# A change to a kernel

A Trainium2 kernel in Tile. Each change is traced through the code before it is run; then its result is given, and at the end why.

## The inputs

From the reference program:

~~~python
D_MODEL = 1024
BATCH = 1
SEQ = 512
DEPTH = 1
GRID_W = 64
CTX_LEN = 256
HEAD_DIM = 64
ATTN_HEADS = 8
ATTN_KV_HEADS = 2
GQA_GROUP = ATTN_HEADS // ATTN_KV_HEADS
RET_HEADS = 8
ATTN_WIDTH = ATTN_HEADS * HEAD_DIM
KV_WIDTH = ATTN_KV_HEADS * HEAD_DIM
RET_WIDTH = RET_HEADS * HEAD_DIM
MIX_WIDTH = ATTN_WIDTH + RET_WIDTH
IN_PROJ_WIDTH = ATTN_WIDTH + 2 * KV_WIDTH + 4 * RET_WIDTH
SPLITS = (ATTN_WIDTH, ATTN_WIDTH + KV_WIDTH, ATTN_WIDTH + 2 * KV_WIDTH,
          ATTN_WIDTH + 2 * KV_WIDTH + RET_WIDTH, ATTN_WIDTH + 2 * KV_WIDTH + 2 * RET_WIDTH,
          ATTN_WIDTH + 2 * KV_WIDTH + 3 * RET_WIDTH)
FFN_HIDDEN = -(-8 * D_MODEL // (3 * 256)) * 256
N_MOD = 6
QBLOCK = 128
RET_CHUNK = 128
ROPE_BASE = 10000.0
ATTN_SCALE = HEAD_DIM ** -0.5
EPS = 1e-6
N_MIXERS = 2
N_HY_LAYERS = (DEPTH + N_MIXERS - 1) // N_MIXERS
N_ML_LAYERS = DEPTH // N_MIXERS
SHORT_W = 3
HY_EMB_BANDS = 16
HY_EMB_DIM = 1 + 2 * HY_EMB_BANDS
HY_FILTER_WIDTH = 64
ML_HEADS = 4
def setup_inputs(seed=0):
    out = dict(first_inputs(seed))
    for name, value in second_inputs(seed + 1).items():
        if name != "x":
            out[name + "_2"] = value
    return out
def setup_inputs(seed=0):
    import zlib
    import numpy as np
    out = dict(_drawn_inputs(seed))
    spreads = {}
    factors = {'g_post_mix': 3.685,
     'g_pre_ffn': 2.929,
     'g_post_ffn': 3.753,
     'q_norm_g': 8.0,
     'k_norm_g': 8.0,
     'mod_b_2': 3.708,
     'norm_g_2': 8.0,
     'final_g_2': 19.845,
     'hy_b_in_2': 8.0,
     'hy_sc_b_2': 8.0,
     'hy_f_b1_2': 8.0,
     'hy_f_b2_2': 8.0,
     'hy_f_b3_2': 7.363,
     'hy_freq_2': 8.0,
     'hy_b_out_2': 200.0,
     'ffn_conv_b_2': 58.98}
    for name, (base, spread) in spreads.items():
        noise = np.random.default_rng([zlib.crc32(name.encode()), seed]).standard_normal(out[name].shape)
        drawn = base * np.exp(spread * noise) if base else spread * noise
        out[name] = jnp.asarray(drawn.astype(out[name].dtype))
    for name, factor in factors.items():
        out[name] = (out[name] * factor).astype(out[name].dtype)
    return out
~~~

## The kernel

This version passes the check below. Parts that the changes do not touch are left out, as marked.

~~~python
import math
from contextlib import ExitStack
import numpy as np
import concourse.bass as bass
from concourse import mybir
from concourse.masks import make_identity
F32 = mybir.dt.float32
F32R = mybir.dt.float32r
AF = mybir.ActivationFunctionType
ALU = mybir.AluOpType
AX = mybir.AxisListType
PSUM = bass.MemoryType.PSUM
DRAM = bass.MemoryType.DRAM
D = 1024
N = 512
NCTX = 256
KD = 8
FH = 2816
EPS = 1e-6
C1 = 6.28125
C2 = 2.0 * math.pi - C1
MAGIC = 12582912.0
PI_LO = 3.1415925
NT4 = 28
NT2 = 12
PARTS1 = ((0, 6), (6, 11))
PARTS2 = ((0, 6), (6, 11))
def build(ctx, tc, d):
    nc = tc.nc
    V, A, G, PE = nc.vector, nc.scalar, nc.gpsimd, nc.tensor
    uid = [0]
    def nm(s):
        uid[0] += 1
        return f"{s}_{uid[0]}"
    const = ctx.enter_context(tc.tile_pool(name="const", bufs=1))
    tmp = ctx.enter_context(tc.tile_pool(name="tmp", bufs=2))
    dram = ctx.enter_context(tc.tile_pool(name="dram", bufs=1, space=DRAM))
    psp = ctx.enter_context(tc.tile_pool(name="psp", bufs=2, space=PSUM))
    def t4(shape, dt=F32):
        return tmp.tile(shape, dt, tag="t4", name=nm("t4"), bufs=NT4)
    def t2(shape, dt=F32):
        return tmp.tile(shape, dt, tag="t2", name=nm("t2"), bufs=NT2)
    def sm(shape, dt=F32):
        return tmp.tile(shape, dt, tag="sm", name=nm("sm"), bufs=12)
    def pa2():
        return psp.tile([128, 2, 512], F32, tag="pa", name=nm("pa"), bufs=2)
    def pb():
        return psp.tile([128, 512], F32, tag="pb", name=nm("pb"), bufs=3)
    def pg():
        return psp.tile([128, 512], F32, tag="pg", name=nm("pg"), bufs=1)
    def f(ap):
        return ap.bitcast(F32)
    def split(hi, lo, src):
        A.activation(hi, src, AF.Copy)
        V.tensor_tensor(lo, src, f(hi), op=ALU.subtract)
    def wload(view, shape, own=True):
        raw = tmp.tile(shape, F32, tag="raw", name=nm("raw"), bufs=4)
        nc.sync.dma_start(out=raw, in_=view)
        if own:
            hi = tmp.tile(shape, F32R, tag="hi", name=nm("hi"), bufs=4)
            lo = tmp.tile(shape, F32R, tag="lo", name=nm("lo"), bufs=4)
        else:
            hi, lo = t4(shape, F32R), t4(shape, F32R)
        split(hi, lo, raw)
        return hi, lo
    def mm3(ps, pairs, start=True, stop=True):
        ops = ([(a, c) for a, b, c, e in pairs] + [(a, e) for a, b, c, e in pairs]
               + [(b, c) for a, b, c, e in pairs])
        for i, (l, r) in enumerate(ops):
            PE.matmul(ps, l, r, start=start and i == 0, stop=stop and i == len(ops) - 1)
    def bcl(a, n):
        return a.rearrange("p (m o) -> p m o", o=1).to_broadcast([a.shape[0], a.shape[1], n])
    def hchunks(n):
        his, los = [], []
        for _ in range(n):
            a = t4([128, 2, 512], F32R)
            his.append(a[:, 0])
            los.append(a[:, 1])
        return his, los
    ident = const.tile([128, 128], F32, name="ident")
    make_identity(nc, ident)
    mhalf = const.tile([128, 8], F32, name="mhalf")
    G.memset(mhalf, -0.5)
    def rstd(out, ms):
        G.tensor_scalar(out, ms, 1.0, EPS, op0=ALU.mult, op1=ALU.add)
        G.tensor_tensor(out, out, mhalf[:, :out.shape[-1]], op=ALU.pow)
    tabs = {}
    def load_tabs(i0, i1):
        raws = {}
        for i in range(i0, i1):
            raws[i] = t2([128, 4, 128])
            nc.sync.dma_start(out=raws[i], in_=d["k_tab"][:, 4 * i:4 * i + 4])
        return raws
    def split_tabs(raws):
        for i, raw in raws.items():
            hl = t4([128, 2, 4, 128], F32R)
            split(hl[:, 0], hl[:, 1], raw)
            tabs[i] = hl
    def tb(i):
        return tabs[i // 4][:, 0, i % 4], tabs[i // 4][:, 1, i % 4]
    def load_tok(src, eng=None):
        t = t4([128, 1024])
        (eng or nc.sync).dma_start(out=t, in_=src)
        return t
    vrows = t2([128, 4, 128])
    nc.sync.dma_start(out=vrows, in_=d["p_rows"].rearrange("(b p) e -> p b e", p=128))
    cols = const.tile([128, 512], F32, name="cols")
    pcol = pb()
    for b in range(4):
        PE.transpose(pcol[:, 128 * b:128 * b + 128], vrows[:, b], ident)
    V.tensor_copy(cols, pcol)
    def col(key, i=0, w=1):
        return cols[:, _ROWS[key] + i:_ROWS[key] + i + w]
    fpar = t4([128, 708])
    for h in range(2):
        nc.sync.dma_start(out=fpar[64 * h:64 * h + 64], in_=d["p_filter"])
    sel12 = const.tile([12, 12, 32], F32, name="sel12")
    V.tensor_copy(sel12, ident[:12, :12].rearrange("p (a o) -> p a o", o=1).to_broadcast([12, 12, 32]))
    selr = const.tile([128, 4, 128], F32, name="selr")
    V.tensor_copy(selr, ident[:, 0:128:32].rearrange("p (a o) -> p a o", o=1).to_broadcast([128, 4, 128]))
    cm = const.tile([128, 2, 8, 32], F32, name="cm")
    V.memset(cm, 0.0)
    csl = const.tile([128, 24], F32, name="csl")
    A.activation(csl, cols[:, 0:24], AF.Silu)
    V.tensor_copy(cm[:, 0, :, 0], csl[:, 0:8])
    V.tensor_copy(cm[:, 0, :, 1], csl[:, 8:16])
    V.tensor_copy(cm[:, 1, :, 0], csl[:, 16:24])
    modc = const.tile([128, 2, 48], F32, name="modc")
    modcc = const.tile([128, 16], F32, name="modcc")
    mrow = {}
    def mod_round(blk, r):
        w = d["w_mod"] if blk == 0 else d["mod_w_2"]
        br = t2([12, 512])
        nc.sync.dma_start(out=br, in_=d["b_mod"] if blk == 0 else d["mod_b_2"])
        ps = pg()
        for k in range(8):
            raws = []
            for h in range(2):
                if blk + r == 0 and k >= 6:
                    raw = t4([128, 1024])
                else:
                    tag = ("raw", "hi", "lo")[k % 3] if blk + r == 0 else "raw"
                    raw = tmp.tile([128, 1024], F32, tag=tag, name=nm("raw"), bufs=4)
                nc.sync.dma_start(out=raw, in_=w[128 * k:128 * k + 128, 2048 * r + 1024 * h:2048 * r + 1024 * h + 1024])
                raws.append(raw)
            for g in range(4):
                PE.matmul(ps[32 * g:32 * g + 32], cm[:, blk, k], raws[g // 2][:, 512 * (g % 2):512 * (g % 2) + 512],
                          start=k == 0, stop=False, tile_position=(0, 32 * g))
            yield
        for g in range(4):
            PE.matmul(ps[32 * g:32 * g + 32], sel12[:, 4 * r + g], br, start=False, stop=True,
                      tile_position=(0, 32 * g))
        ms = tmp.tile([128, 512], F32, tag="ms", name=nm("ms"), bufs=4)
        V.tensor_copy(ms, ps)
        pt = pg()
        for q in range(4):
            PE.transpose(pt[:, 128 * q:128 * q + 128], ms[:, 128 * q:128 * q + 128], ident)
        src = pt.rearrange("p (q g e) -> p g q e", q=4, g=4)
        V.tensor_copy(modc[:, blk, 16 * r:16 * r + 16].rearrange("p (g q) -> p g q", g=4), src[:, :, :, 0])
        if blk == 0 and r == 0:
            V.tensor_copy(modcc.rearrange("p (g q) -> p g q", g=4), src[:, :, :, 1])
        mrow[blk, r] = ms
        yield
    def make_gate(blk, r, g0, gpost):
        dst = t4([128, 1024])
        for h in range(2):
            pg = pb()
            PE.matmul(pg, selr[:, g0 + h], mrow[blk, r], start=True, stop=True)
            o = slice(512 * h, 512 * h + 512)
            if gpost is None:
                A.activation(dst[:, o], pg, AF.Copy)
            else:
                V.tensor_tensor(dst[:, o], pg, gpost[:, o], op=ALU.mult)
        return dst
    scol = const.tile([128, 5, 8], F32, name="scol")
    def make_scale(i, sc, gk, g0=0):
        V.scalar_tensor_tensor(scol[:, i], sc, 1.0, col(gk, g0, 8), op0=ALU.add, op1=ALU.mult)
    wor = []
    def load_wor(ch2):
        t = t4([128, 2, 512])
        for h in range(2):
            src = d["hy_f_wout_2"].rearrange("k (w n) -> k w n", w=2)[:, :, 512 * ch2:512 * ch2 + 512]
            nc.sync.dma_start(out=t[64 * h:64 * h + 64], in_=src)
        wor.append(t)
    first = mod_round(0, 0)
    next(first)
    load_wor(0)
    negt = const.tile([128, 4], F32, name="negt")
    nc.sync.dma_start(out=negt, in_=d["k_negt"])
    delta = t4([128, 1024])
    nc.sync.dma_start(out=delta, in_=d["k_delta"].partition_broadcast(128))
    next(first)
    raws = load_tabs(0, 3)
    for _ in range(6):
        next(first)
    tok_in = {}
    for name, n in (("ctx", 2), ("x", 4)):
        for t in range(n):
            tok_in[name, t] = load_tok(d[name][128 * t:128 * t + 128])
    load_wor(1)
    fbt = fpar[:, 192:196]
    hcur = None
    for l in range(3):
        ps = pb()[:, 0:256]
        for h in range(2):
            p = slice(64 * h, 64 * h + 64)
            if l == 0:
                q = slice(64 * h, 64 * h + 33)
                PE.matmul(ps[p], fpar[q, 0:64], fpar[q, 196 + 256 * h:452 + 256 * h], start=True, stop=True,
                          tile_position=(64 * h, 64 * h))
            else:
                PE.matmul(ps[p], fpar[p, 64 * l:64 * l + 64], hcur[p], start=True, stop=True,
                          tile_position=(64 * h, 64 * h))
# ... lines 214 to 216 left out
        V.tensor_scalar(kq, u, 1.0 / (2.0 * math.pi), MAGIC, op0=ALU.mult, op1=ALU.add)
        V.tensor_scalar(kq, kq, MAGIC, None, op0=ALU.subtract)
        for cst in (C1, C2):
            V.scalar_tensor_tensor(u, kq, -cst, u, op0=ALU.mult, op1=ALU.add)
# ... lines 221 to 231 left out
    kspec = dram.tile([128, 4, 4, 2, 256], F32, name="kspec")
    ones = const.tile([128, 32], F32, name="ones")
    V.memset(ones, 1.0)
    FC = [0, 1, 2, 3]
    FCN = {2: 4, 3: 5}
    FS = [6, 7, 8, 9]
    FSN = {2: 10, 3: 11}
    def fwd_terms(part, name):
        base, neg = (FC, FCN) if part == 0 else (FS, FSN)
        r0 = 0 if name[0] == "P" else 1
        r1 = r0 + 2
        return [(base[r0], r0), (neg[r1] if name[1:] else base[r1], r1)]
    sinv = const.tile([128, 8], F32, name="sinv")
    f_ab, f_in = {}, {}
    def filter_in(q):
        wo = t4([128, 2, 2, 256], F32R)
        split(wo[:, 0], wo[:, 1], wor[q // 2][:, :, 256 * (q % 2):256 * (q % 2) + 256])
        win_ = t4([128, 4, 256])
        for r in range(4):
            A.activation(win_[:, r], delta[:, 256 * q:256 * q + 256], AF.Exp, scale=negt[:, r:r + 1])
        f_in[q] = wo, win_
# ... lines 253 to 262 left out
                            win_[:, r:r + 1].to_broadcast([128, 2, 256]), op=ALU.mult)
            if r == 0:
                V.memset(hv[0:1, 1], 0.0)
            hvs.append(hv)
        for r in range(4):
            sa = t2([128, 2, 256])
            for i, op in enumerate((ALU.add, ALU.subtract)):
                G.tensor_tensor(sa[:, i], hvs[r][:, 0], hvs[r][:, 1], op=op)
            sas.append(sa)
        for r in range(4):
            hl = t4([128, 2, 2, 256], F32R)
            split(hl[:, 0], hl[:, 1], sas[r])
            ab.append(hl)
        for r in range(4):
            av_ = t2([128, 512])
            A.activation(av_, hvs[r].rearrange("p w e -> p (w e)"), AF.Abs)
            avs.append(av_)
        ps = pb()
        for c in range(2):
            for n in range(8):
                PE.matmul(ps[:, 32 * c:32 * c + 32], avs[n // 2][:, 256 * (n % 2) + 128 * c:256 * (n % 2) + 128 * c + 128],
                          ones, start=n == 0, stop=n == 7)
        V.reciprocal(sinv[:, 2 * q:2 * q + 2], ps[:, 0:64:32])
        f_ab[q] = ab
    def filter_dft(q):
        ab = f_ab.pop(q)
        kb = [t4([128, 2, 2, 256]) for _ in range(2)]
        def tr(ps, part, tpart, name):
            mm3(ps, [(tb(ti)[0], tb(ti)[1], ab[r][:, 0, part], ab[r][:, 1, part]) for ti, r in fwd_terms(tpart, name)])
        for i, (pn_, qn_) in enumerate((("P", "Q"), ("P'", "Q'"))):
            ps = pa2()
            for part in range(2):
                o = slice(256 * part, 256 * part + 256)
                tr(ps[:, 0, o], part, part, pn_)
                tr(ps[:, 1, o], part, part if i == 0 else 1 - part, qn_)
            qs_ = t2([128, 512])
            if i == 0:
                A.activation(qs_, ps[:, 1], AF.Copy)
            else:
                A.activation(qs_[:, 0:256], ps[:, 1, 0:256], AF.Copy)
                A.activation(qs_[:, 256:512], ps[:, 1, 256:512], AF.Copy, scale=-1.0)
            for n, op in enumerate((ALU.add, ALU.subtract)):
                V.tensor_tensor(kb[n][:, i].rearrange("p a e -> p (a e)"), ps[:, 0], qs_, op=op)
        for n in range(2):
            nc.sync.dma_start(out=kspec[:, q, 2 * n:2 * n + 2], in_=kb[n])
    for _ in first:
        pass
    make_scale(0, modc[:, 0, 8:16], "g_pre_mix")
    make_scale(1, modcc[:, 8:16], "g_pre_mix")
    def fillers1():
        yield from mod_round(0, 1)
        yield from mod_round(0, 2)
        make_scale(2, modc[:, 0, 32:40], "g_pre_ffn")
    def fillers2():
        for r in range(3):
            yield from mod_round(1, r)
        make_scale(3, modc[:, 1, 8:16], "norm_g", 0)
        make_scale(4, modc[:, 1, 32:40], "norm_g", 8)
    filler = [fillers1(), fillers2()]
    def fill(i, n=1):
        for _ in range(n):
            next(filler[i], None)
    class NormT:
        def __init__(self, scale, bias, hi, lo):
            self.scale, self.bias, self.hi, self.lo, self.xh = scale, bias, hi, lo, {}
        def tile(self, t, src, keep=True):
            ss = sm([128, 2])
            xn = t4([128, 1024]) if keep else src
            junk = tmp.tile([128, 1024], F32, tag="junk", name=nm("junk"), bufs=1)
            A.activation(junk, src, AF.Square, scale=1.0 / 32, accum_out=ss[:, 0:1])
            rstd(ss[:, 1:2], ss[:, 0:1])
            V.tensor_scalar(xn, src, ss[:, 1:2], None, op0=ALU.mult)
            self.xh[t] = xn
        def pair(self, t):
            scale, bias = self.scale, self.bias
            o = slice(128 * (t - 1), 128 * (t - 1) + 256)
            for c0 in range(0, 8, 2):
                ps = pb()
                for c in range(c0, c0 + 2):
                    for u in range(2):
                        p0 = 256 * (c - c0) + 128 * u
                        PE.transpose(ps[:, p0:p0 + 128], self.xh[t - 1 + u][:, 128 * c:128 * c + 128], ident)
                hf = t2([128, 512])
                for c in range(c0, c0 + 2):
                    pc = ps[:, 256 * (c - c0):256 * (c - c0) + 256]
                    hc = hf[:, 256 * (c - c0):256 * (c - c0) + 256]
                    A.activation(self.hi[c][:, o], pc, AF.Identity, bias=bias[:, c:c + 1], scale=scale[:, c:c + 1])
                    V.tensor_scalar(hc, pc, scale[:, c:c + 1], bias[:, c:c + 1], op0=ALU.mult, op1=ALU.add)
                    eng = G if c0 % 4 == 2 else V
                    eng.tensor_tensor(self.lo[c][:, o], hc, f(self.hi[c][:, o]), op=ALU.subtract)
    c_hi, c_lo = [], []
    for _ in range(4):
        t = t4([128, 2, 2, 256], F32R)
        c_hi += [t[:, 0, i] for i in range(2)]
        c_lo += [t[:, 1, i] for i in range(2)]
    split_tabs(raws)
    filter_in(0)
    for q in range(5):
        if q < 3:
            filter_in(q + 1)
        if q < 4:
            filter_taps(q)
        if q > 0:
            filter_dft(q - 1)
    ntc = NormT(scol[:, 1], modcc[:, 0:8], c_hi, c_lo)
    for t in range(2):
        ntc.tile(t, tok_in["ctx", t], keep=False)
    h_hi, h_lo = hchunks(8)
    nt = NormT(scol[:, 0], modc[:, 0, 0:8], h_hi, h_lo)
    for t in range(4):
        nt.tile(t, tok_in["x", t], keep=False)
# ... lines 374 to 378 left out
    pbc = const.tile([128, 144], F32, name="pbc")
# ... lines 380 to 386 left out
    rpos = const.tile([128, 4], F32, name="rpos")
    nc.sync.dma_start(out=rpos, in_=d["k_rpos"])
    lg = const.tile([128, 2, 8], F32, name="lg")
    A.activation(lg, pbc[:, 128:144].rearrange("p (a e) -> p a e", a=2), AF.Exp)
    V.tensor_scalar(lg, lg, -1.0, None, op0=ALU.mult)
    qdec = const.tile([128, 8, 2], F32, name="qdec")
    kdec = const.tile([128, 8, 2], F32, name="kdec")
    for i in range(2):
        A.activation(qdec[:, :, i], lg[:, i], AF.Exp, scale=rpos[:, i:i + 1])
        A.activation(kdec[:, :, i], lg[:, i], AF.Exp, scale=rpos[:, 2 + i:3 + i])
    V.tensor_scalar(kdec, kdec, 0.125, None, op0=ALU.mult)
    cdec = const.tile([128, 8], F32, name="cdec")
    for i in range(2):
# ... lines 400 to 411 left out
    def proj(c0, w, toks):
        out = {}
        big = [pa2(), pa2()]
        for t in toks:
            out[t] = pb() if t in ("c0", "c1") else big[t // 2][:, t % 2]
        ks = 1024 // w
        for k0 in range(0, 8, ks):
            wh, wl = wload(win[:, k0:k0 + ks, c0:c0 + w], [128, ks, w])
            for t in toks:
                xh, xl, u = (c_hi, c_lo, int(t[1])) if t in ("c0", "c1") else (h_hi, h_lo, t)
                s = slice(128 * u, 128 * u + 128)
                mm3(out[t][:, :w], [(xh[k0 + k][:, s], xl[k0 + k][:, s], wh[:, k], wl[:, k]) for k in range(ks)],
                    start=k0 == 0, stop=k0 + ks == 8)
        return out
    def rope_apply(out, src, cosb, sinb, nh):
        s3 = src.rearrange("p (h e) -> p h e", h=nh)
        bc = lambda a: a.rearrange("p (o e) -> p o e", o=1).to_broadcast([128, nh, 64])
        a = t2([128, nh, 64])
        b = t2([128, nh, 64])
        V.tensor_tensor(a, s3, bc(cosb), op=ALU.mult)
        V.tensor_tensor(b, s3, bc(sinb), op=ALU.mult)
        G.tensor_tensor(out[:, :, 0:32], a[:, :, 0:32], b[:, :, 32:64], op=ALU.subtract)
        G.tensor_tensor(out[:, :, 32:64], b[:, :, 0:32], a[:, :, 32:64], op=ALU.add)
    def T4(dst, src_of, eng=None):
        pt = pb()
        for c in range(4):
            PE.transpose(pt[:, 128 * c:128 * c + 128], src_of(c), ident)
        A.activation(dst, pt.rearrange("p (c e) -> p c e", c=4), AF.Copy)
    ALLT = ["c0", "c1", 0, 1, 2, 3]
    vr = [t4([128, 2, 512]) for _ in range(2)]
    vrc = t4([128, 2, 512])
    vch = lambda k: vrc[:, int(k[1])] if k in ("c0", "c1") else vr[k // 2][:, k % 2]
    pv = proj(1792, 512, ALLT)
    for t in ALLT:
        A.activation(vch(t), pv[t], AF.Copy)
    kT = [t4([128, 4, 256]) for _ in range(2)]
    st = [t4([128, 2, 512]) for _ in range(2)]
    stn = lambda n: st[n // 2][:, n % 2]
    pk = proj(1280, 512, ["c0", "c1", 0, 3, 1, 2])
    kfb = {}
    cur = [None]
    def state_step(s, cf, cb):
        ps = pb()
# ... lines 455 to 465 left out
        if s < 4:
# ... lines 467 to 469 left out
            A.activation(stn(4 - s)[64:128], cur[0][64:128], AF.Copy)
        else:
            V.tensor_tensor(stn(3)[0:64], dec[0:64], ps[0:64], op=ALU.add)
            V.tensor_tensor(stn(0)[64:128], dec[64:128], ps[64:128], op=ALU.add)
    for ta, tb_, steps in (("c0", "c1", (0, 1)), (0, 3, (2,)), (1, 2, (3, 4))):
        for t in (ta, tb_):
            ps = pk[t]
            kfb[t] = t4([128, 8, 2, 64])
            if t in ("c0", "c1"):
                for i in range(2):
                    V.tensor_tensor(kfb[t][:, :, i], ps.rearrange("p (h e) -> p h e", h=8), bcl(kdec[:, :, i], 64), op=ALU.mult)
            else:
                kn = t2([128, 8, 64])
                rope_apply(kn, ps, rope[:, 0, t], rope[:, 1, t], 8)
                for i in range(2):
                    G.tensor_tensor(kfb[t][:, :, i], kn, bcl(kdec[:, :, i], 64), op=ALU.mult)
                T4(kT[t // 2][:, :, 128 * (t % 2):128 * (t % 2) + 128],
                   lambda c: kn[:, 2 * c:2 * c + 2].rearrange("p h e -> p (h e)"))
        for i, s in enumerate(steps):
            state_step(s, ta if i == 0 else tb_, tb_ if i == 0 else ta)
    pq = proj(768, 512, [0, 1, 2, 3])
    qn, qT, qfT = {}, {}, {}
    for t in range(4):
        qn_ = t2([128, 8, 64])
        rope_apply(qn_, pq[t], rope[:, 0, t], rope[:, 1, t], 8)
        qT[t] = t2([128, 4, 128])
        T4(qT[t], lambda c: qn_[:, 2 * c:2 * c + 2].rearrange("p h e -> p (h e)"))
        qfb = t4([128, 8, 2, 64])
        for i in range(2):
            G.tensor_tensor(qfb[:, :, i], qn_, bcl(qdec[:, :, i], 64), op=ALU.mult)
        qfT[t] = t4([128, 8, 128])
        for hh in range(2):
            T4(qfT[t][:, 4 * hh:4 * hh + 4], lambda c: qfb[:, 4 * hh + c].rearrange("p i e -> p (i e)"))
    rhl = [t4([128, 2, 4, 128], F32R) for _ in range(4)]
    r_hi = [lambda t, c=c: rhl[t][:, 0, c] for c in range(4)]
    r_lo = [lambda t, c=c: rhl[t][:, 1, c] for c in range(4)]
    pg_ = proj(2304, 512, [0, 1, 2, 3])
    sgate = [t4([128, 2, 512]) for _ in range(2)]
# ... lines 508 to 510 left out
    def r_score(t):
        am = t4([128, 8, 128])
        for hh in range(2):
            pt = pb()
            for c in range(4):
                p0 = 64 * hh
                PE.matmul(pt[:, 128 * c:128 * c + 128], kT[t // 2][p0:p0 + 64, c, 128 * (t % 2):128 * (t % 2) + 128],
                          qT[t][p0:p0 + 64, c], start=True, stop=True)
            V.tensor_tensor(am[:, hh:8:2], pt.rearrange("p (c e) -> p c e", c=4), mask[:, hh:8:2], op=ALU.mult)
        ams[t] = am
    def r_out(t):
        po = pb()
        for h in range(8):
            s = slice(64 * h, 64 * h + 64)
            PE.matmul(po[:, s], ams[t][:, h], vr[t // 2][:, t % 2, s], start=True, stop=False)
            PE.matmul(po[:, s], qfT[t][:, h], stn(t)[:, s], start=False, stop=True)
        o3 = po.rearrange("p (h e) -> p h e", h=8)
        mu = sm([128, 3, 8])
        V.tensor_reduce(mu[:, 0], o3, axis=AX.X, op=ALU.add)
        V.tensor_scalar(mu[:, 0], mu[:, 0], 1.0 / 64, None, op0=ALU.mult)
        oc = t2([128, 8, 64])
        V.tensor_tensor(oc, o3, bcl(mu[:, 0], 64), op=ALU.subtract)
        sq = t2([128, 8, 64])
        A.activation(sq, oc, AF.Square, scale=0.125)
        V.tensor_reduce(mu[:, 1], sq, axis=AX.X, op=ALU.add)
        rstd(mu[:, 2], mu[:, 1])
        sg = sgate[t // 2][:, t % 2]
        G.tensor_tensor(oc, oc, bcl(mu[:, 2], 64), op=ALU.mult)
        V.tensor_tensor(sg, sg, oc.rearrange("p h e -> p (h e)"), op=ALU.mult)
    def r_trans(t):
        sg = sgate[t // 2][:, t % 2]
        pt = pb()
        for c in range(4):
            PE.transpose(pt[:, 128 * c:128 * c + 128], sg[:, 128 * c:128 * c + 128], ident)
        hl = rhl[t]
        p3 = pt.rearrange("p (c e) -> p c e", c=4)
        A.activation(hl[:, 0], p3, AF.Copy)
        V.tensor_tensor(hl[:, 1], p3, f(hl[:, 0]), op=ALU.subtract)
    akT = [[t4([128, 2, 384], F32R) for _ in range(2)] for _ in range(2)]
    av = [t4([128, 3, 2, 128], F32R) for _ in range(2)]
    pkv = proj(512, 256, ALLT)
    def akv(t):
        ps = pkv[ALLT[t]]
        ss = sm([128, 2, 2])
        sq = t2([128, 128])
        A.activation(sq, ps[:, 0:128], AF.Square, scale=0.125)
        V.tensor_reduce(ss[:, 0], sq.rearrange("p (h e) -> p h e", h=2), axis=AX.X, op=ALU.add)
        rstd(ss[:, 1], ss[:, 0])
        kn = t2([128, 2, 64])
        if t < 2:
            V.tensor_tensor(kn, ps[:, 0:128].rearrange("p (h e) -> p h e", h=2),
                            qkg[:, 1].rearrange("p (o e) -> p o e", o=1).to_broadcast([128, 2, 64]), op=ALU.mult)
        else:
            rope_apply(kn, ps[:, 0:128], ropeg[:, 1, 0, t - 2], ropeg[:, 1, 1, t - 2], 2)
        kf = t2([128, 2, 64])
        V.tensor_tensor(kf, kn, bcl(ss[:, 1], 64), op=ALU.mult)
        kk = t2([128, 2, 2, 2, 64], F32R)
        A.activation(kk[:, :, 0], kf.rearrange("p h (o e) -> p h o e", o=1).to_broadcast([128, 2, 2, 64]), AF.Copy)
        for i in range(2):
            V.tensor_tensor(kk[:, :, 1, i], kf, f(kk[:, :, 0, 0]), op=ALU.subtract)
        pt = pb()
        for g in range(2):
            for l in range(2):
                o = 256 * g + 128 * l
                PE.transpose(pt[:, o:o + 128], f(kk[:, g, l]).rearrange("p i e -> p (i e)"), ident)
        for g in range(2):
            A.activation(akT[g][t // 3][:, :, 128 * (t % 3):128 * (t % 3) + 128],
                         pt[:, 256 * g:256 * g + 256].rearrange("p (l e) -> p l e", l=2), AF.Copy)
        vps = ps[:, 128:256].rearrange("p (h e) -> p h e", h=2)
        va = av[t // 3][:, t % 3]
        A.activation(va[:, :, 0:64], vps, AF.Copy)
        V.tensor_tensor(va[:, :, 64:128], vps, f(va[:, :, 0:64]), op=ALU.subtract)
    r_score(0)
    r_out(0)
    r_score(1)
    for t in range(6):
        akv(t)
        if t == 1:
            r_out(1)
            r_score(2)
        if t == 3:
            r_trans(0)
            r_out(2)
            r_score(3)
        fill(0)
    aqT = [t4([128, 2, 512], F32R) for _ in range(4)]
    paq = proj(0, 512, [0, 1, 2, 3])
    def aq(t):
        ps = paq[t]
        ss = sm([128, 2, 8])
        sq = t2([128, 512])
        A.activation(sq, ps, AF.Square, scale=0.125)
        V.tensor_reduce(ss[:, 0], sq.rearrange("p (h e) -> p h e", h=8), axis=AX.X, op=ALU.add)
        rstd(ss[:, 1], ss[:, 0])
        qn_ = t2([128, 8, 64])
        rope_apply(qn_, ps, ropeg[:, 0, 0, t], ropeg[:, 0, 1, t], 8)
        qf = t2([128, 8, 64])
        V.tensor_tensor(qf, qn_, bcl(ss[:, 1], 64), op=ALU.mult)
        qs = t4([128, 8, 128], F32R)
        A.activation(qs[:, :, 0:64], qf, AF.Copy)
        V.tensor_tensor(qs[:, :, 64:128], qf, f(qs[:, :, 0:64]), op=ALU.subtract)
        for hh in range(2):
            pt = pb()
            for c in range(4):
                PE.transpose(pt[:, 128 * c:128 * c + 128], f(qs[:, 4 * hh + c]), ident)
            for c2 in range(2):
                A.activation(aqT[2 * hh + c2][:, :, 128 * t:128 * t + 128],
                             pt[:, 256 * c2:256 * c2 + 256].rearrange("p (c e) -> p c e", c=2), AF.Copy)
    aq(0)
    r_trans(1)
    r_out(3)
    aq(1)
    r_trans(2)
    aq(2)
    r_trans(3)
    aq(3)
    def rowvec(key):
        t = t4([128, 1024])
        nc.sync.dma_start(out=t, in_=d[key].partition_broadcast(128))
        return t
    m_hi, m_lo = hchunks(4)
    att = {}
    steps = [(h, qh, u) for h in range(8) for qh in range(2) for u in range(2)]
    pns, pTs = {}, {}
    def a_score(h, qh, u):
        g, t = h // 4, 2 * qh + u
        s2 = pa2()
        for kh in range(2):
            for l in range(2):
                PE.matmul(s2[:, kh, 0:384], aqT[h // 2][:, h % 2, 128 * t:128 * t + 128], akT[g][kh][:, l],
                          start=l == 0, stop=l == 1)
        mx = sm([128, 4])
        V.tensor_reduce(mx[:, 0:1], s2[:, :, 0:384], axis=AX.XY, op=ALU.max)
        V.tensor_scalar(mx[:, 1:2], mx[:, 0:1], -0.125, None, op0=ALU.mult)
        pn = t4([128, 2, 384])
        A.activation(pn, s2[:, :, 0:384], AF.Exp, bias=mx[:, 1:2], scale=0.125, accum_out=mx[:, 2:3])
        V.reciprocal(mx[:, 3:4], mx[:, 2:3])
        G.tensor_scalar(pn, pn, mx[:, 3:4], 1.0, op0=ALU.mult, op1=ALU.mult)
        pns[h, qh, u] = pn
    def a_trans(h, qh, u):
        if u == 0:
            pTs[h, qh] = [[t4([128, 3, 256], F32R) for _ in range(2)] for _ in range(2)]
        pT = pTs[h, qh]
        pn = pns.pop((h, qh, u))
        for kh in range(2):
            pt = pb()
            for c in range(3):
                PE.transpose(pt[:, 128 * c:128 * c + 128], pn[:, kh, 128 * c:128 * c + 128], ident)
            p3 = pt[:, :384].rearrange("p (c e) -> p c e", c=3)
            o = slice(128 * u, 128 * u + 128)
            A.activation(pT[kh][0][:, :, o], p3, AF.Copy)
            V.tensor_tensor(pT[kh][1][:, :, o], p3, f(pT[kh][0][:, :, o]), op=ALU.subtract)
    def a_out(h, qh):
        pT = pTs.pop((h, qh))
        if h % 2 == 0 and qh == 0:
            att[h // 2] = t2([128, 512])
        po = pb()[:, 0:256]
        n = 0
        for i in range(2):
            for kc in range(6):
                PE.matmul(po, av[kc // 3][:, kc % 3, h // 4], pT[kc // 3][i][:, kc % 3], start=n == 0, stop=n == 11)
                n += 1
        lo = t2([64, 256])
        A.activation(lo, po[64:128], AF.Copy)
        V.tensor_tensor(att[h // 2][64 * (h % 2):64 * (h % 2) + 64, 256 * qh:256 * qh + 256], po[0:64], lo, op=ALU.add)
        if h % 2 == 1 and qh == 1:
            split(m_hi[h // 2], m_lo[h // 2], att.pop(h // 2))
    LAG = 2
    for i in range(len(steps) + LAG + 1):
        if i < len(steps):
            a_score(*steps[i])
        if 0 <= i - LAG < len(steps):
            a_trans(*steps[i - LAG])
        if i - LAG - 1 >= 0 and steps[i - LAG - 1][2] == 1:
            a_out(*steps[i - LAG - 1][:2])
        if i % 2 == 1:
            fill(0)
    fill(0, 99)
    def at(a, t):
        return a(t) if callable(a) else a[:, 128 * t:128 * t + 128]
    def out_mm(ps, w, hi, lo, k0, t, nk):
        mm3(ps, [(at(hi[k0 + k], t), at(lo[k0 + k], t), w[0][:, k], w[1][:, k]) for k in range(2)],
            start=k0 == 0, stop=k0 + 2 == nk)
    def out_load(view, k, hf):
        return wload(view[:, k:k + 2, 512 * hf:512 * hf + 512], [128, 2, 512])
    def out_part(view, hi, lo, nk, n0, finish):
        for hf in range(2):
            big = pa2()
            po = [big[:, 0], big[:, 1]]
            if hf == 0:
                big = pa2()
                po += [big[:, 0], big[:, 1]]
            else:
                po += [pb(), pb()]
            for k0 in range(0, nk, 2):
                w = out_load(view, n0 + k0, hf)
                for t in range(4):
                    out_mm(po[t], w, hi, lo, k0, t, nk)
                if k0 % 4 == 2:
                    fill(1)
            for t in range(4):
                finish(t, hf, po[t])
    def out_last(view, hi, lo, nk, n0, finish):
        po = [[pb(), pb()], [pb(), pg()]]
        for p in range(2):
            if p == 1:
                for t in range(2):
                    big = pa2()
                    po.append([big[:, 0], big[:, 1]])
            for k0 in range(0, nk, 2):
                ws = [out_load(view, n0 + k0, hf) for hf in range(2)]
                for t in (2 * p, 2 * p + 1):
                    for hf in range(2):
                        out_mm(po[t][hf], ws[hf], hi, lo, k0, t, nk)
                if p == 1 and k0 in (0, 2):
                    finish(k0 // 2, po[k0 // 2])
        for t in (2, 3):
            finish(t, po[t])
    gate = make_gate(0, 1, 0, rowvec("g_post_mix"))
    xt = [load_tok(d["x"][128 * t:128 * t + 128]) for t in range(4)]
    f_hi, f_lo = hchunks(8)
    nt0 = NormT(scol[:, 2], modc[:, 0, 24:32], f_hi, f_lo)
    xsave = dram.tile([512, 1024], F32, name="xsave")
    def finish(t, po):
        ss = sm([128, 4])
        for h in range(2):
            junk = t2([128, 512])
            A.activation(junk, po[h], AF.Square, scale=1.0 / 32, accum_out=ss[:, h:h + 1])
        V.tensor_scalar(ss[:, 2:3], ss[:, 0:1], ss[:, 1:2], EPS, op0=ALU.add, op1=ALU.add)
        G.tensor_tensor(ss[:, 3:4], ss[:, 2:3], mhalf[:, 0:1], op=ALU.pow)
        for h in range(2):
            o = slice(512 * h, 512 * h + 512)
            g_ = t2([128, 512])
            V.scalar_tensor_tensor(g_, po[h], ss[:, 3:4], gate[:, o], op0=ALU.mult, op1=ALU.mult)
            V.tensor_tensor(xt[t][:, o], xt[t][:, o], g_, op=ALU.add)
        nc.sync.dma_start(out=xsave[128 * t:128 * t + 128], in_=xt[t])
        nt0.tile(t, xt[t])
        if t == 1:
            nt0.pair(1)
    out_last(d["w_out"].rearrange("(k p) n -> p k n", p=128), m_hi + r_hi, m_lo + r_lo, 8, 0, finish)
    def up_pair(view, c0, hi, lo, ps):
        for k0 in range(0, 8, 4):
            wh, wl = wload(view[:, k0:k0 + 4, c0:c0 + 256], [128, 4, 256])
            for i in range(2):
                s = slice(128 * i, 128 * i + 128)
                mm3(ps[i], [(wh[:, k, s], wl[:, k, s], hi[k0 + k], lo[k0 + k]) for k in range(4)],
                    start=k0 == 0, stop=k0 == 4)
            if k0 == 0:
                fill(1)
        return ps
    def up_first(view, cs, hi, lo, pss, mid):
        ws = [[wload(view[:, k0:k0 + 4, c0:c0 + 256], [128, 4, 256]) for k0 in (0, 4)] for c0 in cs]
        for th in range(2):
            o = slice(256 * th, 256 * th + 256)
            for w, ps in zip(ws, pss):
                for i in range(2):
                    s = slice(128 * i, 128 * i + 128)
                    mm3(ps[i][:, o], [(w[k // 4][0][:, k % 4, s], w[k // 4][1][:, k % 4, s], hi[k][:, o], lo[k][:, o])
                                      for k in range(8)])
            if th == 0:
                mid()
    def pairs_ps():
        big = pa2()
        return [big[:, 0], big[:, 1]], [pb(), pb()]
    def ffn(hi, lo, w_up, w_dn, act, part_done, start, finish, parts, mid):
        upv = w_up.rearrange("(k p) n -> p k n", p=128)
        dnv = w_dn.rearrange("(k p) n -> p k n", p=128)
        for part, (p0, p1) in enumerate(parts):
            nch = 2 * (p1 - p0)
            hh, hl = [], []
            for jp in range(p0, p1):
                a_, b_ = hchunks(2)
                hh += a_
                hl += b_
                cs = (FH + 256 * jp, 256 * jp)
                pss = pairs_ps()
                if jp == 0:
                    up_first(upv, cs, hi, lo, pss, mid)
                else:
                    for c0, ps in zip(cs, pss):
                        up_pair(upv, c0, hi, lo, ps)
                if jp == 0:
                    fill(1, 2)
                for i in range(2):
                    j = 2 * jp + i
                    act(j, pss[1][i], pss[0][i], hh[j - 2 * p0], hl[j - 2 * p0])
            if part == len(parts) - 1:
                fill(1, 99)
                start()
                out_last(dnv, hh, hl, nch, 2 * p0, finish)
            else:
                out_part(dnv, hh, hl, nch, 2 * p0, part_done)
    def act1(j, ap, bp, oh, ol):
        s = t2([128, 512])
        A.activation(s, ap, AF.Silu)
        V.tensor_tensor(s, s, bp, op=ALU.mult)
        split(oh, ol, s)
    y, un = {}, {}
    u_hi, u_lo = [], []
    nt1 = NormT(scol[:, 3], modc[:, 1, 0:8], u_hi, u_lo)
    def part1(t, hf, ps):
        if hf == 0:
            y[t] = t4([128, 1024])
        A.activation(y[t][:, 512 * hf:512 * hf + 512], ps, AF.Copy)
    def start1():
        un["gate"] = make_gate(0, 2, 2, rowvec("g_post_ffn"))
        un["x"] = [load_tok(xsave[128 * t:128 * t + 128]) for t in range(4)]
    def finish1(t, po):
        ss = sm([128, 2])
        for h in range(2):
            o = slice(512 * h, 512 * h + 512)
            V.tensor_tensor(y[t][:, o], po[h], y[t][:, o], op=ALU.add)
        junk = tmp.tile([128, 1024], F32, tag="junk", name=nm("junk"), bufs=1)
        A.activation(junk, y[t], AF.Square, scale=1.0 / 32, accum_out=ss[:, 0:1])
        rstd(ss[:, 1:2], ss[:, 0:1])
        V.scalar_tensor_tensor(y[t], y[t], ss[:, 1:2], un["gate"], op0=ALU.mult, op1=ALU.mult)
        V.tensor_tensor(y[t], un["x"][t], y[t], op=ALU.add)
        nc.sync.dma_start(out=xsave[128 * t:128 * t + 128], in_=y[t])
        nt1.tile(t, y[t])
        if t == 1:
            h, l = hchunks(8)
            u_hi.extend(h)
            u_lo.extend(l)
            nt1.pair(1)
    ffn(f_hi, f_lo, d["w_ffn_in"], d["w_ffn_out"], act1, part1, start1, finish1, PARTS1, lambda: nt0.pair(3))
    split_tabs(load_tabs(0, 6))
    hin = d["hy_w_in_2"].rearrange("(k p) n -> p k n", p=128)
    cbias = const.tile([128, 24], F32, name="cbias")
    V.tensor_tensor(cbias, col("sc_w", 24, 24), col("hy_b_in", 0, 24), op=ALU.mult)
    V.tensor_tensor(cbias, cbias, col("sc_b", 0, 24), op=ALU.add)
    def hy_conv(ps, cidx, out):
        pr = t2([128, 512])
        A.activation(pr, ps, AF.Identity, bias=col("hy_b_in", cidx))
        A.activation(out, ps, AF.Identity, bias=cbias[:, cidx:cidx + 1], scale=col("sc_w", 24 + cidx))
        V.scalar_tensor_tensor(out[:, 1:512], pr[:, 0:511], col("sc_w", cidx), out[:, 1:512], op0=ALU.mult, op1=ALU.add)
        V.scalar_tensor_tensor(out[:, 0:511], pr[:, 1:512], col("sc_w", 48 + cidx), out[:, 0:511], op0=ALU.mult, op1=ALU.add)
    z = {}
    def hy_z(cp):
        cs = (1024 + 256 * cp, 2048 + 256 * cp)
        pss = pairs_ps()
        if cp == 0:
            up_first(hin, cs, u_hi, u_lo, pss, lambda: nt1.pair(3))
        else:
            for c0, ps in zip(cs, pss):
                up_pair(hin, c0, u_hi, u_lo, ps)
# ... lines 856 to 864 left out
    def hy_x0(cp):
        big = pa2()
        p0 = up_pair(hin, 256 * cp, u_hi, u_lo, [big[:, 0], big[:, 1]])
        h, l = hchunks(2)
        for i in range(2):
            c = 2 * cp + i
            a_ = t2([128, 512])
            hy_conv(p0[i], c, a_)
            V.tensor_tensor(a_, a_, z[cp][:, i], op=ALU.mult)
            split(h[i], l[i], a_)
        o_hi.extend(h)
        o_lo.extend(l)
    IC0, IC1, IC2, IC2N, IC3, IS0N, IS1N, IS2, IS2N, IS3, IS3N, IC1N = range(12, 24)
    def hy_long(cb):
# ... lines 879 to 891 left out
        def trz(ps, name):
            for pt_ in range(2):
                mm3(ps[:, 256 * pt_:256 * pt_ + 256],
                    [(tb(ti)[0], tb(ti)[1], zT[0][:, r], zT[1][:, r]) for ti, r in fwd_terms(pt_, name)])
        Z = [t4([128, 2, 512]) for _ in range(2)]
        Zk = lambda k: Z[k // 2][:, k % 2]
        pp = pa2()
        trz(pp[:, 0], "P")
# ... lines 900 to 913 left out
        Y = [t4([128, 2, 2, 256]) for _ in range(2)]
        Yk = lambda k: Y[k // 2][:, k % 2]
        for k in (0, 2, 1, 3):
            t_ = t2([128, 2, 256])
# ... lines 918 to 924 left out
        E = []
# ... lines 926 to 961 left out
    for cp in range(1, 4):
        hy_x0(cp)
    gate1 = make_gate(1, 1, 0, None)
    bo = rowvec("hy_b_out_2")
    G.tensor_tensor(bo, bo, gate1, op=ALU.mult)
# ... lines 967 to 972 left out
    def finish_h(t, po):
        for h in range(2):
            o = slice(512 * h, 512 * h + 512)
            g_ = t2([128, 512])
            V.tensor_tensor(g_, po[h], gate1[:, o], op=ALU.mult)
            V.tensor_tensor(xt[t][:, o], xt[t][:, o], g_, op=ALU.add)
        nt2.tile(t, xt[t])
        if t == 1:
            nt2.pair(1)
    out_last(d["hy_w_out_2"].rearrange("(k p) n -> p k n", p=128), o_hi, o_lo, 8, 0, finish_h)
    def cw(tap, j):
        i = 22 * tap + j
        return col("conv_w", i) if i < 99 else col("conv_w2", i - 99)
    def act2(j, ap, gp, oh, ol):
        acc = t2([128, 512])
# ... lines 988 to 1001 left out
        split(oh, ol, acc)
    gate2 = make_gate(1, 2, 2, None)
    fg = rowvec("final_g_2")
    def part2(t, hf, ps):
        o = slice(512 * hf, 512 * hf + 512)
        g_ = t2([128, 512])
        V.tensor_tensor(g_, ps, gate2[:, o], op=ALU.mult)
        G.tensor_tensor(xt[t][:, o], xt[t][:, o], g_, op=ALU.add)
    def finish2(t, po):
        for h in range(2):
            o = slice(512 * h, 512 * h + 512)
            g_ = t2([128, 512])
            V.tensor_tensor(g_, po[h], gate2[:, o], op=ALU.mult)
            V.tensor_tensor(xt[t][:, o], xt[t][:, o], g_, op=ALU.add)
        ss = sm([128, 2])
        junk = t4([128, 1024])
        A.activation(junk, xt[t], AF.Square, scale=1.0 / 32, accum_out=ss[:, 0:1])
        rstd(ss[:, 1:2], ss[:, 0:1])
        V.scalar_tensor_tensor(junk, xt[t], ss[:, 1:2], fg, op0=ALU.mult, op1=ALU.mult)
        nc.sync.dma_start(out=d["out"][128 * t:128 * t + 128], in_=junk)
    ffn(f_hi, f_lo, d["ffn_w_up_2"], d["ffn_w_down_2"], act2, part2, lambda: None, finish2, PARTS2, lambda: nt2.pair(3))
def _constants():
    f4 = np.float32
    tok = np.arange(N)
    inv = np.power(f4(10000.0), -np.arange(16, dtype=f4) / f4(16)).astype(f4)
    ang = np.concatenate([(tok // 64).astype(f4)[:, None] * inv, (tok % 64).astype(f4)[:, None] * inv], -1).astype(f4)
    cos, sin = np.cos(ang).astype(f4), np.sin(ang).astype(f4)
    perm = (4 * np.arange(128)[None, :] + np.arange(4)[:, None]).reshape(-1)
    t = np.linspace(0.0, 1.0, N).astype(f4)
    w = (f4(2.0 * math.pi) * np.arange(N, dtype=f4) / f4(N)).astype(f4)
    bands = np.linspace(1e-4, 15.0, 16).astype(f4)
    bw = (bands[None, :] * w[:, None]).astype(f4)
    pos = np.concatenate([t[:, None], np.cos(bw), -np.sin(bw)], -1).astype(f4)
    delta = np.abs(np.linspace(math.log(1e-2) / 1.5, math.log(1e-2) / 0.3, D)).astype(f4)
    j = np.arange(128)
    diff = (j[None, :] - j[:, None]).astype(f4)
    dist = np.stack([np.maximum(diff, 0), np.maximum(-diff, 0), 0.125 * (diff >= 0), 0.125 * (diff <= 0)], 1).astype(f4)
    rpos = np.stack([j + 1, 128 - j, 127 - j, j], 1).astype(f4)
    fr = np.arange(128)
    C, S = [], []
    for r in range(4):
        n = 4 * np.arange(128) + r
        th = np.pi * ((2 * fr[None, :] + 1) * n[:, None] % 2048) / 1024.0
        C.append(np.cos(th))
        S.append(np.sin(th))
# ... lines 1047 to 1057 left out
_ROWS = {
# ... lines 1059 to 1061 left out
_SHAPES = {
# ... lines 1063 to 1068 left out
def _arrays(inputs):
    g = lambda k: np.asarray(inputs[k])
    k = _constants()
    a = {name: np.ascontiguousarray(g(name)).reshape(shape) for name, shape in _SHAPES.items()}
# ... lines 1073 to 1094 left out
def kernel(**inputs):
# ... lines 1096 to 1100 left out
    for name, a in arrays.items():
        d[name[3:]] = nc.dram_tensor(name, a.shape, mybir.dt.from_np(a.dtype), kind="ExternalInput").ap()
    d["out"] = nc.dram_tensor("out_0", (N, D), F32, kind="ExternalOutput").ap()
# ... lines 1104 to 1108 left out
~~~

## The check

Each version is built for the chip and then run in the instruction-level simulator with its race detector on. The run must end, and the outputs must be finite and agree with the reference within bounds. A version can fail by a data race, a semaphore race, a deadlock, NaN or inf, wrong values, a read of memory that it has not written, or a refusal by the build. The simulator fills memory that was never written with NaN and refuses most reads of bytes that still belong to an earlier tile. Tile gives a tile its slot at its first write; tiles of one tag take their slots in the order in which the code first writes them, while other ready work may be reordered; a deadlock over slots is found when the kernel is built.

## Change 1, to the kernel above

~~~diff
--- before.py
+++ after.py
@@ -22,6 +22,8 @@
 MAGIC = 12582912.0
 PI_LO = 3.1415925
 NT4 = 28
+FA = lambda i: i%2
+NEND = 2
 NT2 = 12
 PARTS1 = ((0, 6), (6, 11))
 PARTS2 = ((0, 6), (6, 11))
@@ -150,7 +152,7 @@
         for g in range(4):
             PE.matmul(ps[32 * g:32 * g + 32], sel12[:, 4 * r + g], br, start=False, stop=True,
                       tile_position=(0, 32 * g))
-        ms = tmp.tile([128, 512], F32, tag="ms", name=nm("ms"), bufs=4)
+        ms = t2([128, 512]) if r == 0 else tmp.tile([128, 512], F32, tag="ms", name=nm("ms"), bufs=4)
         V.tensor_copy(ms, ps)
         pt = pg()
         for q in range(4):
@@ -159,7 +161,8 @@
         V.tensor_copy(modc[:, blk, 16 * r:16 * r + 16].rearrange("p (g q) -> p g q", g=4), src[:, :, :, 0])
         if blk == 0 and r == 0:
             V.tensor_copy(modcc.rearrange("p (g q) -> p g q", g=4), src[:, :, :, 1])
-        mrow[blk, r] = ms
+        if r > 0:
+            mrow[blk, r] = ms
         yield
     def make_gate(blk, r, g0, gpost):
         dst = t4([128, 1024])
@@ -309,19 +312,19 @@
         pass
     make_scale(0, modc[:, 0, 8:16], "g_pre_mix")
     make_scale(1, modcc[:, 8:16], "g_pre_mix")
-    def fillers1():
+    def fillers():
         yield from mod_round(0, 1)
         yield from mod_round(0, 2)
         make_scale(2, modc[:, 0, 32:40], "g_pre_ffn")
-    def fillers2():
         for r in range(3):
             yield from mod_round(1, r)
         make_scale(3, modc[:, 1, 8:16], "norm_g", 0)
         make_scale(4, modc[:, 1, 32:40], "norm_g", 8)
-    filler = [fillers1(), fillers2()]
-    def fill(i, n=1):
+        yield
+    filler = fillers()
+    def fill(n=1):
         for _ in range(n):
-            next(filler[i], None)
+            next(filler, None)
     class NormT:
         def __init__(self, scale, bias, hi, lo):
             self.scale, self.bias, self.hi, self.lo, self.xh = scale, bias, hi, lo, {}
@@ -592,7 +595,7 @@
             r_trans(0)
             r_out(2)
             r_score(3)
-        fill(0)
+        fill()
     aqT = [t4([128, 2, 512], F32R) for _ in range(4)]
     paq = proj(0, 512, [0, 1, 2, 3])
     def aq(t):
@@ -683,9 +686,8 @@
             a_trans(*steps[i - LAG])
         if i - LAG - 1 >= 0 and steps[i - LAG - 1][2] == 1:
             a_out(*steps[i - LAG - 1][:2])
-        if i % 2 == 1:
-            fill(0)
-    fill(0, 99)
+        fill(FA(i))
+    fill(NEND)
     def at(a, t):
         return a(t) if callable(a) else a[:, 128 * t:128 * t + 128]
     def out_mm(ps, w, hi, lo, k0, t, nk):
@@ -707,7 +709,7 @@
                 for t in range(4):
                     out_mm(po[t], w, hi, lo, k0, t, nk)
                 if k0 % 4 == 2:
-                    fill(1)
+                    fill()
             for t in range(4):
                 finish(t, hf, po[t])
     def out_last(view, hi, lo, nk, n0, finish):
@@ -756,7 +758,7 @@
                 mm3(ps[i], [(wh[:, k, s], wl[:, k, s], hi[k0 + k], lo[k0 + k]) for k in range(4)],
                     start=k0 == 0, stop=k0 == 4)
             if k0 == 0:
-                fill(1)
+                fill()
         return ps
     def up_first(view, cs, hi, lo, pss, mid):
         ws = [[wload(view[:, k0:k0 + 4, c0:c0 + 256], [128, 4, 256]) for k0 in (0, 4)] for c0 in cs]
@@ -790,12 +792,12 @@
                     for c0, ps in zip(cs, pss):
                         up_pair(upv, c0, hi, lo, ps)
                 if jp == 0:
-                    fill(1, 2)
+                    fill(2)
                 for i in range(2):
                     j = 2 * jp + i
                     act(j, pss[1][i], pss[0][i], hh[j - 2 * p0], hl[j - 2 * p0])
             if part == len(parts) - 1:
-                fill(1, 99)
+                fill(99)
                 start()
                 out_last(dnv, hh, hl, nch, 2 * p0, finish)
             else:
~~~

### Trace

1. The diff, hunk by hunk.
 - Constants: `FA = lambda i: i%2` and `NEND = 2` are added.
 - `mod_round`, `ms`: for `r == 0` the tile moves from tag "ms" (4 slots) to tag "t2" (12 slots); shape [128, 512] F32 is unchanged.
 - `mrow[blk, r] = ms` becomes conditional on `r > 0`.
 - `fillers1` and `fillers2` merge into one generator, with a final `yield`; `fill` loses its generator index.
 - `akv` loop: `fill(0)` becomes `fill()`, one trip.
 - Attention loop: `if i % 2 == 1: fill(0)` becomes `fill(FA(i))`; `fill(0, 99)` becomes `fill(NEND)`.
 - `out_part`, `up_pair`: `fill(1)` becomes `fill()`.
 - `ffn`: `fill(1, 2)` becomes `fill(2)`, and `fill(1, 99)` becomes `fill(99)`.
 - Touched indirectly: PSUM tag "pg" (1 slot), SBUF tags "raw" (4 slots), "t2" and "ms", and the tiles `modc` and `scol`.

2. `ms` on tag "t2". Its shape of 128 x 512 F32 is 2 KiB per partition, the same as some other t2 tiles, such as `br = t2([12, 512])`. `V.tensor_copy(ms, ps)` writes it, and four `PE.transpose(... ms[...], ident)` read it in the same trip. No later reader exists if `mrow[blk, 0]` is not used. The callers are `make_gate(0, 1, ...)`, `make_gate(0, 2, ...)`, `make_gate(1, 1, ...)` and `make_gate(1, 2, ...)`, all with r > 0. The slot is therefore released right after the transposes, and the "ms" tag now serves exactly four tiles in four slots. This closes at the `make_gate` calls.

3. Yields per round. `for k in range(8)` yields once per k, and one more `yield` ends the round, so each `mod_round` costs 9 `next` calls. In the merged generator, calls 1 to 9 are round (0,1) and calls 10 to 18 are round (0,2). Call 19 runs `make_scale(2, ...)` and then k = 0 of round (1,0). Calls 19 to 26 are k = 0..7 of round (1,0), and call 27 emits its bias matmuls, the copy to `ms` and the transposes. Rounds (1,1) and (1,2) take calls 28 to 45, and call 46 runs `make_scale(3)` and `make_scale(4)`.

4. Calls made by the end of attention. `for t in range(6)` around `akv` gives 6. `steps` has 8 * 2 * 2 = 32 entries and `LAG = 2`, so the loop runs i = 0..34. First trips: i = 0 gives `fill(0)`, nothing, and i = 1 gives one call. Middle trip: i = 17 gives one. Last trip: i = 34 gives none. The odd values 1..33 number 17. Then `fill(NEND)` adds 2, so the total is 6 + 17 + 2 = 25.

5. Do the first gate and scale have their inputs? `make_gate(0, 1, 0, ...)` reads `mrow[0, 1]`, stored in call 9, at i = 5. `scol[:, 2]` is written in call 19, the 13th odd trip, i = 25. `modc[:, 0, 24:32]` comes from round (0,1), and `modc[:, 0, 32:40]` from round (0,2). All are emitted before `finish` and `nt0` read them, so no read of unwritten bytes arises here.

6. State left by 25 calls. 25 - 18 = 7, so round (1,0) has emitted k = 0..6 and stands at the yield after k = 6. Its `ps = pg()` received its slot at the first matmul, k = 0, in call 19. Still unemitted are the k = 7 matmuls, the `sel12` matmuls with `stop=True`, and `V.tensor_copy(ms, ps)`, the only reader. The old code ran `fill(0, 99)`, with `fillers1` exhausted by then, and `fillers2` had not begun, so no "pg" tile was open at this point. Does anything claim "pg" before call 27?

7. Next uses of "pg". `out_last` runs `po = [[pb(), pb()], [pb(), pg()]]`, and `out_last(d["w_out"]...)` is called after the attention. Between `fill(NEND)` and that call stand `make_gate`, `load_tok`, `hchunks` and definitions. Inside `make_gate` the name `pg` is local, `pg = pb()`, so it does not touch the tag. `out_last` contains no `fill`. So `po[1][1]` is a second tile of a one-slot tag, first written at p = 0, k0 = 0, t = 1, hf = 1, while the first tile still has accesses to come.

8. Can the scheduler pull the rest of round (1,0) forward to free the slot? The slot is freed after `V.tensor_copy(ms, ps)`, which needs the k = 7 matmuls, which need two `raw` tiles of tag "raw" with 4 slots. The code first emits them in later fills: `fill(2)` after `up_first` in `ffn`. Before them in the "raw" order stand the `out_last` loads, 2 (p) * 4 (k0) * 2 (hf) = 16, and the `up_first` loads, 2 * 2 = 4. Tiles of one tag are first written in code order, so k = 7 waits for those 20 tiles.

9. How far do those 20 get? k0 = 0 and k0 = 2 take 4 "raw", 4 "hi" and 4 "lo" slots, and the splits free the raws. k0 = 4 and k0 = 6 refill the 4 raws, but their splits need "hi"/"lo" slots. `ws[1]` of k0 = 0 is read by `out_mm(po[1][1], ws[1], ...)`, which waits for the "pg" slot. At most `ws[0]` of k0 = 0 is free of that wait, since its last reader is `out_mm(po[1][0], ws[0], ...)`, so one more split may go. The next needs the slot of `ws[1]`. The raw ring stops with later `out_last` loads unserved, and k = 7 is behind all of them.

10. The circle is thus: `po[1][1]` waits for "pg"; "pg" waits for the k = 7 matmuls; those wait for "raw" slots; "raw" waits for "hi"/"lo" slots; and those wait for the matmuls into `po[1][1]`. The `up_first` loads ahead of k = 7, whose raws the splits free, feed matmuls on `f_hi`, which only `finish` of this same `out_last` fills through `nt0.pair(1)`. No other exit shows in the printed lines.

11. Remaining places. In `ffn` for the first FFN, `out_part` uses only `pa2()` and `pb()`, so an open "pg" would do no harm there. By `fill(99)` before `start()` all 46 calls are made, so `out_last` for `w_ffn_out` would meet a closed tag, and `make_scale(3)` would precede `nt1`. `mrow[1, 1]` and `mrow[1, 2]` would exist before `gate1` and `gate2`. These places hold up.

12. Left-out lines (`state_step`, `hy_z`, `hy_long`, `act2`, `filter_taps`) are not guessed at. Any unchanged `fill(0)` there would now do nothing, and the printed count of 25 stands.

13. Weighing. The only fault found is the second "pg" tile claimed mid-round: 25 calls stop inside round (1,0), whereas a safe stop would fall on a round boundary (18 or 27). The cycle follows from slot order, not from timing, so it is met on every schedule, while slots are assigned in the build. The forecast is a deadlock over slots, found when the kernel is built.

Verdict before the run: it deadlocks (chance of passing: 4 in 100).

### Result

The version deadlocked.

~~~text
DeadlockException: Deadlock detected!
Tile pg_858_4130 (needed by I-4161, InstMatmult from kernel.py::72) is waiting for a slot of tag 'pg' of pool 'psp' (bufs=1); all of that tag's slots are held by pg_763_3775.
Tile hi_886_4279 (needed by I-4281, InstActivation from kernel.py::56) is waiting for a slot of tag 'hi' of pool 'tmp' (bufs=4); all of that tag's slots are held by hi_863_4139, hi_869_4175, hi_875_4211, hi_881_4247.
Tile raw_921_4439 (needed by I-4440, InstDMACopy from kernel.py::60) is waiting for a slot of tag 'raw' of pool 'tmp' (bufs=4); all of that tag's slots are held by raw_885_4277, raw_888_4283, raw_899_4334, raw_902_4340.
Tile pb_917_4415 (needed by I-4416, InstMatmult from kernel.py::347) is waiting for a slot of tag 'pb' of pool 'psp' (bufs=3); all of that tag's slots are held by pb_857_4129, pb_913_4391, pb_915_4403.
If the tiles on a line above must be live at the same time, raise bufs= for their tag or give some of them another tag.
  line 1106, in kernel: with _tile.TileContext(nc, schedule_with_timeline_sim=True) as tc, ExitStack() as ctx:
~~~

## Trying a fix

Steps 6 and 7 found it: pg_763 is round (1,0)'s open `ps`, pg_858 is `po[1][1]`. The four held "hi" tiles are `ws[1]` for p = 0; raw_921 waits behind them. `NEND = 2` sets it off. The repair must supply calls 26 and 27, closing the round.

~~~diff
--- before.py
+++ after.py
@@ -24,5 +24,5 @@
 NT4 = 28
 FA = lambda i: i%2
-NEND = 2
+NEND = 4
 NT2 = 12
 PARTS1 = ((0, 6), (6, 11))
~~~

6 + 17 + 4 = 27 calls end round (1,0), so its "pg" tiles are read and released before `out_last`. The first FFN then offers 2 + 10 + 6 + 10 = 28 calls where 19 remain, and `fill(99)` stands behind them. "ms" still gets four tiles for four slots. The risk is a hidden fault in the two "t2" `ms` tiles or an argument to `fill` in a left-out line; both look small. Chance of passing: 93 in 100.

The patched version passed the check.

The pass confirms that 27 calls leave no "pg" tile open before `out_last`, and that the two `ms` tiles on tag "t2" fit. It was not run on a chip. The patch cures the fault and keeps the merged generator. The end of round (1,0) now comes before `out_last` in code order and no longer in the first FFN. `NEND` stays tied to `FA`, `len(steps)`, `LAG` and the six calls around `akv`: a change there needs a new count. No run tested the hunks one by one.

## Why change 1 failed

The rule is the slot rule of the check, and the message shows it: a tile of a one-slot tag must have its last use before the next tile of that tag is first written, and tiles of one tag are first written in code order. Before the change, `fillers1` was exhausted and `fillers2` had not begun, so no "pg" tile was open at `out_last`.

On a chip. The build stops while the instructions are being ordered, so no program exists and nothing reaches a chip.

The trace in hindsight. The forecast was right. Steps 6 and 7 decided it, after the count of 25 in step 4.

Step 9 is false in detail: "At most `ws[0]` of k0 = 0 is free" and "one more split may go". All four hf = 0 weights of p = 0 were freed, and all eight of its splits ran. The raws held, raw_885, raw_888, raw_899 and raw_902, belong by numbering to p = 1, k0 = 0 and 2. "k0 = 4 and k0 = 6 refill the 4 raws" as the stopping place is false likewise. The conclusion that "raw" stalls ahead of k = 7 stands.

In step 10, "which only `finish` of this same `out_last` fills through `nt0.pair(1)`" is false for columns 256 to 511 of `f_hi`: `nt0.pair(3)`, the `mid` of `up_first`, fills those, though it too needs tiles from `finish`.

In step 13, 18 is not a safe stop: it leaves no "pg" tile open, but `make_scale(2, ...)` runs only in call 19, so `nt0.pair(1)` would read `scol[:, 2]` before it is written.

The result settles step 8's doubt. No step rested on left-out lines.

To carry over. When a generator that holds a one-slot tile across yields is merged or repaired, count its `next` calls up to the next claim of that tag. A stop where no such tile is open is safe for that tag. Where one is open, its remaining accesses must be able to run without the work that waits for the slot; here the order of tag "raw" forbade that. Check also that the calls made by then have written what the next code reads.
